# A change to a kernel

A Trainium2 kernel in raw Bass. Each change is traced through the code before it is run; then its result is given, and at the end why.

## The inputs

From the reference program:

~~~python
D_MODEL = 1024
BATCH = 1
SEQ = 1024
DEPTH = 1
DEC_BATCH = 1
DEC_SEQ = 32
PAST_LEN = 256
CHUNK = 64
N_HEADS_A = 16
N_KV_A = 2
HEAD_DIM_A = 64
GROUP_A = N_HEADS_A // N_KV_A
WINDOW = 128
WINDOW_CHUNKS = WINDOW // CHUNK
KV_WIN = min(WINDOW, PAST_LEN)
N_HEADS_B = 4
DQK_B = 128
DV_B = 256
D_FF = 2816
CONV_W = 3
LN_EPS = 1e-5
ALPHA = (2 * DEPTH) ** 0.25
BETA = (8 * DEPTH) ** -0.25
Q_A = N_HEADS_A * HEAD_DIM_A
KV_A_W = N_KV_A * HEAD_DIM_A
QK_B = N_HEADS_B * DQK_B
V_B = N_HEADS_B * DV_B
Z_PARTS = (Q_A, KV_A_W, KV_A_W, QK_B, QK_B, V_B, N_HEADS_B, N_HEADS_B, V_B, D_MODEL, D_MODEL)
Z_WIDTH = int(sum(Z_PARTS))
Z_OFFSETS = tuple(int(v) for v in np.cumsum(Z_PARTS)[:-1])
kernel_name = 'streaming_swa_mlstm_convffn_hybrid_step'
~~~

The reference program's inputs, by name, type and shape:

~~~text
x_prompt: float32 [1, 1024, 1024]
x_sample: float32 [1, 32, 1024]
cache_attn_k: float32 [1, 1, 128, 2, 64]
cache_attn_v: float32 [1, 1, 128, 2, 64]
state_mlstm_C: float32 [1, 1, 4, 256, 128]
state_mlstm_n: float32 [1, 1, 4, 128]
state_mlstm_m: float32 [1, 1, 4]
state_ffn_conv: float32 [1, 1, 2, 5632]
c_prompt: float32 [1, 1024]
c_sample: float32 [1, 1024]
w_ada: float32 [1, 1024, 6144]
b_ada: float32 [1, 6144]
w_in: float32 [1, 1024, 6408]
b_igate: float32 [1, 4]
b_fgate: float32 [1, 4]
attn_sinks: float32 [1, 16]
mlstm_norm_w: float32 [1, 1024]
w_proj_a: float32 [1, 1024, 1024]
w_proj_b: float32 [1, 1024, 1024]
w_out: float32 [1, 1024, 1024]
ln1_w: float32 [1, 1024]
ln1_b: float32 [1, 1024]
w_up: float32 [1, 1024, 5632]
b_up: float32 [1, 5632]
conv_w: float32 [1, 3, 5632]
conv_b: float32 [1, 5632]
w_down: float32 [1, 2816, 1024]
ln2_w: float32 [1, 1024]
ln2_b: float32 [1, 1024]
~~~

## The kernel

This version passes the check below. Parts that the changes do not touch are left out, as marked.

~~~python
from contextlib import ExitStack
import numpy as np
import concourse.bass as bass
from concourse import mybir
F32 = mybir.dt.float32
F32R = mybir.dt.float32r
ALU = mybir.AluOpType
ACT = mybir.ActivationFunctionType
AX = mybir.AxisListType
P = 128
D = 1024
KT = D // P
TP, TS = 1024, 32
# ... lines 14 to 16 left out
CH = 64
NCH = TP // CH
# ... lines 19 to 22 left out
NLC = TP // LC
UT = 5632 // P
FG = UT // 4
# ... lines 26 to 31 left out
P_ML = P_ATT + NCH + 1
# ... lines 33 to 35 left out
P_OUT = P_PB + KT
P_FFN = P_OUT + KT
LN1_STEPS = NT * KT // 2
N_PANEL = P_FFN + 6 * FG
M_LN1 = P_FFN
M_FFN = M_LN1 + 1
M_LN2 = M_FFN + 12 * FG
# ... lines 43 to 48 left out
def ml_part(c):
    if isinstance(c, int) and c >= NLC - 2:
        return PPC * (NLC - 2) + 2 * (c - NLC + 2), (0, 3, 6, 9, 12)
    return c * PPC, ((6, 9, 12, 15, 18) if isinstance(c, int) and c == 0 else (0, 5, 9, 14, 18))
def wait(eng, sem, v):
    if isinstance(v, int) and v <= 0:
        return
    eng.wait_ge(sem, v)
def build(nc, io):
    ctx = ExitStack()
    with ctx:
# ... lines 60 to 75 left out
        def after(name, shape, dt=F32):
# ... lines 77 to 144 left out
        fc = after("ffn_consts", [P, FG, 4, 8])
        cs = after("conv_out", [P, FG, 4, 4])
# ... lines 147 to 155 left out
        raw_used, split_begun, w_hi, w_ready, w_start = sem("raw_used"), sem("split_begun"), sem("w_hi"), sem("w_ready"), sem("w_start")
# ... lines 157 to 188 left out
        def hslot(q):
            return ST[:, (2 + q % 12 // 3) % 4, (q % 3) * NW:(q % 3 + 1) * NW]
        adaT_tmp = at("adaT_tmp", [P, 2, D], o_S + 8192)[:, :, :]
        def yb_stage(m):
            return (ST[:, 0, 0:T], ST[:, 1, 0:T]) if m % 2 == 0 else (XC[:, KT - 2, :], XC[:, KT - 1, :])
        def pieces(n):
            a, b = n * NW, (n + 1) * NW
            return [(a, b, 0)] if b <= TP else [(a, TP, 0), (TP, b, 1)]
        @block.sync
        def _(sp):
            def panel_pair(i):
                for s in range(2):
                    wait(sp, raw_used, 2 * i + s - 1)
                    sp.dma_start(raw[:, s, :], io["w_panels"][bass.ds(i * 2 + s, 1), :, :].rearrange("o p n -> p (o n)"))\
                      .then_inc(raw_in[s], 16)
            for m in range(KT):
                for i in range(2):
                    q = 2 * m + i
                    wait(sp, ada_used, q - KT + 1)
                    sp.dma_start(ada[:, q % KT, :], io["w_ada"][i * KT + m]).then_inc(ada_in[q % KT], 16)
# ... lines 209 to 215 stand in the diff
                    sp.wait_ge(y_rdy, 3 * n + i + 1)
                    sp.dma_start(io["y"][:, a:b, n * NW:(n + 1) * NW], XC[:, a:b, n * NW:(n + 1) * NW]).then_inc(y_out, 16)
            sp.wait_ge(y_out, 16 * 3 * NT)
        @block.gpsimd
        def _(pool):
            def split_pair(i, both=False):
                for s in range(2):
                    pool.wait_ge(raw_in[s], (i + 1) * 16)
                    if both and s:
# ... lines 225 to 231 stand in the diff
                    pool.wait_ge(w_hi, i * 2 + s + 1)
                    nc.gpsimd.tensor_tensor(whl[:, s, 1, :], raw[:, s, :], whl[:, s, 0, :].bitcast(F32), ALU.subtract)\
                      .then_inc(w_ready, 1)
# ... lines 235 to 241 stand in the diff
                n, k = divmod(q, KT)
                cols = slice(n * NW, (n + 1) * NW)
                pool.wait_ge(h2_hi, q + 1)
# ... lines 245 to 251 stand in the diff
                wait(pool, s1_add, k - 1)
                nc.gpsimd.tensor_tensor(lsum[:, 0, :], XC[:, 0, :] if k == 1 else lsum[:, 0, :], XC[:, k, :], ALU.add)\
                  .then_inc(s1_add, 1)
            k0 = LN2_CUTS[2]
            for n in range(NT):
                cols = slice(n * NW, (n + 1) * NW)
                pool.wait_ge(ln_bc, n + 1)
                nc.gpsimd.tensor_tensor(XC[:, k0:KT, cols], XC[:, k0:KT, cols], lsum[:, 0:1, cols].to_broadcast([P, KT - k0, NW]),
                                        ALU.mult).then_inc(ln_m, 1)
                pool.wait_ge(ln_m, n + 1)
                pool.wait_ge(ln_bn, n + 1)
                nc.gpsimd.tensor_tensor(XC[:, k0:KT, cols], XC[:, k0:KT, cols], lsum[:, 1:2, cols].to_broadcast([P, KT - k0, NW]),
                                        ALU.add).then_inc(ln_p, 1)
        @block.tensor
        def _(pe):
            mm = nc.tensor.matmul
            def gemm_half(p, slot, n, half, rhs):
                if n == 0 and half == 0:
                    pe.wait_ge(w_ready, p + 1)
                if half == 0:
# ... lines 272 to 284 left out
            for m in range(KT + 4):
# ... lines 286 to 293 left out
                    for i in range(2):
                        q = 2 * m + i
                        pe.wait_ge(ada_in[q % KT], (q // KT + 1) * 16)
                        for k in range(KT):
                            last = mm(px[0:2, 3, i * P:(i + 1) * P], silu[:, 1, k, :], ada[:, q % KT, k * P:(k + 1) * P],
                                      start=(k == 0), stop=(k == KT - 1))
                        last.then_inc(ada_used, 1)
                for p in range(2):
                    k = m - 2 - 2 * p
                    if not 0 <= k < KT:
                        continue
                    if p == 0:
                        pe.wait_ge(h_lo, k + 1)
                    if k == 0:
                        pe.wait_ge(w_ready, p + 1)
                    for j, (wi, xi) in enumerate(((0, 0), (0, 1), (1, 0))):
                        for n in range(NT):
                            last = mm((acc, px)[p][:, n, 0:NW], whl[:, p, wi, k * P:(k + 1) * P],
                                      XA[:, xi, k, n * NW:(n + 1) * NW], start=(k == 0 and j == 0),
                                      stop=(k == KT - 1 and j == 2))
                            if n == 0 and j == 0 and (p, k) in ((0, 0), (1, KT - 2)):
# ... lines 315 to 321 stand in the diff
            for p in range(KT, P_ATT):
                for n in range(NT):
                    gemm(p, p % 2, n, XA)
            def att_scores(c, a, par, g, w, kb):
                if g == 0:
                    pe.wait_ge(st_rdy, c + 1)
                wait(pe, s_used, a)
                if g == 0:
                    if w > kb:
                        nc.tensor.transpose(px[0:w - kb, 0, 384:512], vs[:, par, 0:w - kb], ident[:, :])
                    nc.tensor.transpose(px[0:kb, 1, 384:512], vs[:, par, w - kb:w], ident[:, :])
                for j in range(4):
                    last = mm(px[:, j // 2, (j % 2) * BAND:(j % 2) * BAND + w], qs[:, par, 4 * g + j, :], ks[:, par, g, 0:w],
                              start=True, stop=True, skip_group_check=True)
                last.then_inc(s_rdy, 1)
            def att_transpose(a, g, w, kb):
                pe.wait_ge(pn_rdy, a + 1)
                wait(pe, pt_rdy, a)
                for j in range(4):
                    if w > kb:
                        nc.tensor.transpose(px[0:w - kb, 2, j * P:(j + 1) * P], pb[:, g, j, 0:w - kb], ident[:, :])
# ... lines 343 to 352 left out
                    last = mm(out, vt[0:kb, par, 1, g * 64:g * 64 + 64], ptb[0:kb, :, 64 * e:64 * e + 64],
                              start=(w == kb), stop=True)
                last.then_inc(pv_rdy, 1)
            def att_chunk(c, par, w, kb, wp, kbp):
                slot = (P_ATT + par) % 2
                first = isinstance(c, int) and c == 0
                for g in range(2):
                    if first and g == 0:
                        for half in range(2):
                            gemm_half(P_ATT, slot, 0, half, XA)
                        att_scores(0, 0, 0, 0, w, kb)
                        gemm_half(P_ATT, slot, 1, 0, XA)
                        continue
                    before = (c * 2 - 1, 1 - par, 1, wp, kbp) if g == 0 else (c * 2, par, 0, w, kb)
                    att_scores(c, c * 2 + g, par, g, w, kb)
                    gemm_half(c + P_ATT, slot, *divmod(3 * g, 2), XA)
                    att_transpose(before[0], before[2], before[3], before[4])
                    gemm_half(c + P_ATT, slot, *divmod(3 * g + 1, 2), XA)
                    att_values(*before)
                    gemm_half(c + P_ATT, slot, *divmod(3 * g + 2, 2), XA)
            att_chunk(0, 0, CH, CH, 0, 0)
# ... lines 374 to 380 stand in the diff
            att_transpose(2 * NCH + 1, 1, WIN + TS, TS)
            att_values(2 * NCH + 1, 0, 1, WIN + TS, TS)
            for n in range(NT - 1):
                gemm(P_ML, P_ML % 2, n, XA)
            pe.wait_ge(row_d, 2)
            pe.wait_ge(ml_in, 16 * 3)
            for c in range(NLC + 1):
                L = LC if c < NLC else TS
                nc.tensor.transpose(px[0:L, 0, 4 * c:4 * c + 4], rowC[:, c * LC:c * LC + L], ident[0:HB, 0:HB])
                nc.tensor.transpose(px[0:L, 0, 64 + 4 * c:68 + 4 * c], rowM[:, c * LC:c * LC + L], ident[0:HB, 0:HB])
            for h in range(HB):
                last = mm(px[:, 0, 128 + 9 * h:137 + 9 * h], sel[:, h, :], mprow[:, :], start=True, stop=True)
            last.then_inc(row_p, 1)
            gemm(P_ML, P_ML % 2, NT - 1, XA)
            def ml_unit(c, r, par, h, L):
                u = c * 4 + h
                z = zc[:, par, :, :]
                smp = isinstance(c, int) and c == NLC
                q0, cuts = ml_part(c)
                part = list(range(cuts[h], cuts[h + 1]))
                def share(n):
                    for i in part[:n]:
                        b = i // 6
                        slot = (P_ML + b + (q0 if isinstance(c, int) else par)) % 2
# ... lines 405 to 408 left out
                if isinstance(c, int) and c == 0 and h == 0:
# ... lines 410 to 412 left out
                tok = slice(c * LC, c * LC + L) if isinstance(c, int) else bass.ds(c * LC, L)
# ... lines 414 to 417 left out
                nc.tensor.transpose(px[0:L, 1, 2 * P:3 * P], z[:, 9 + 2 * h, 0:L], ident[:, :]).then_inc(kvt_rdy, 1)
                share(2)
                pe.wait_ge(kv_rdy, u + 1)
                pe.wait_ge(p_rdy, u + 1)
                wait(pe, e_done, u)
                st = cst[:, 1 if smp else 0, h, :]
                mm(px[0:L, 2, 0:DV + 1], pt[0:L, 0:L], va[0:L, :], start=True, stop=False)
                mm(px[0:L, 2, 0:DV + 1], qg[:, 0:L], st, start=False, stop=True)
                mm(px[:, 3, 0:DV + 1], kw[0:L, :], va[0:L, :], start=True, stop=True).then_inc(nu_rdy, 1)
                share(1)
                if not (isinstance(c, int) and c == 0) and h in (1, 2):
                    ml_turn(c - 1, h - 1, LC)
                share(2)
            def ml_turn(c, b, L):
                if b == 0:
                    pe.wait_ge(hn_rdy, c + 1)
                wait(pe, ht_cp, c * 2 + b)
                for j in range(4):
                    last = nc.tensor.transpose(px[:, 4, j * P:j * P + L], hn[0:L, 2 * b + j // 2, (j % 2) * P:(j % 2) * P + P],
                                               ident[0:L, 0:L])
                last.then_inc(ht_rdy, 1)
# ... lines 439 to 445 stand in the diff
            for c in range(NLC - 2, NLC):
                for h in range(HB):
                    ml_unit(c, NLC // 2 - 1, c % 2, h, LC)
# ... lines 449 to 455 stand in the diff
            def gemm_first(p, rhs, ready):
                pe.wait_ge(w_ready, p + 1)
                for k in range(KT):
                    pe.wait_ge(ready, k + 1)
                    for j, (wi, xi) in enumerate(((0, 0), (0, 1), (1, 0))):
                        for n in range(NT):
                            if k == 0 and j == 0:
                                pe.wait_ge(acc_free[n], p)
                            last = mm(acc[:, n, 0:NW], whl[:, p % 2, wi, k * P:(k + 1) * P], rhs[:, xi, k, n * NW:(n + 1) * NW],
                                      start=(k == 0 and j == 0), stop=(k == KT - 1 and j == 2))
                            if k == 0 and j == 0 and n == 0:
                                last.then_inc(w_start, 1)
                            if k == KT - 1 and j == 2:
                                last.then_inc(acc_ready[n], 1)
            for n in range(NT):
                pe.wait_ge(ya_lo, KT * (n + 1))
                gemm(P_PA, P_PA % 2, n, XA)
            for b in range(2):
                ml_turn(NLC, b, TS)
            for n in range(NT):
                gemm(P_PA + 1, (P_PA + 1) % 2, n, XA)
# ... lines 477 to 526 left out
                                          start=(k == 0 and q == 0), stop=(k == 1 and q == 2))
                                if m % 4 == 0 and n == 0 and k == 0 and q == 0:
                                    last.then_inc(w_start, 1)
                        last.then_inc(acc_ready[n], 1)
            for n in range(NT):
                pe.wait_ge(h2_lo, KT * (n + 1))
                for i in range(2):
                    if n == 0:
                        pe.wait_ge(w_ready, P_FFN + i + 1)
                    if i == 0:
                        pe.wait_ge(acc_free[n], M_FFN)
                    for k in range(KT):
                        for j, (wi, xi) in enumerate(((0, 0), (0, 1), (1, 0))):
                            last = mm((acc, px)[i][:, n, 0:NW], whl[:, i, wi, k * P:(k + 1) * P], XA[:, xi, k, n * NW:(n + 1) * NW],
                                      start=(k == 0 and j == 0), stop=(k == KT - 1 and j == 2))
                            if k == 0 and j == 0 and (i, n) in ((0, 0), (1, NT - 1)):
                                last.then_inc(w_start, 1)
                    last.then_inc(acc_ready[n], 1)
            for i in range(2, 4):
                up(P_FFN + i, M_FFN + i, i)
            def ffn_iter(j, par):
# ... lines 548 to 554 stand in the diff
            ln_sum(1)
            ln_spread(M_LN2, 1)
        @block.scalar
        def _(act):
            A = nc.scalar.activation
            act.dma_start(small[:, :], io["small"]).then_inc(c_in, 16)
            act.dma_start(ident[:, :], io["ident"]).then_inc(c_in, 16)
            act.dma_start(ones[:, :], io["ones"]).then_inc(c_in, 16)
            act.wait_ge(c_in, 48)
            A(silu[:, 0, :, :], small[:, C_C:C_C + 16].rearrange("p (k s) -> p k s", s=2), ACT.Sigmoid).then_inc(sl_e, 1)
            for m in range(KT + 1):
                if m < KT:
                    act.wait_ge(ada_used, 2 * m + 2)
                    wait(act, ada_col, m - 1)
                    A(mrow[:, m % 2, :], px[0:2, 3, 0:2 * P], ACT.Copy).then_inc(ada_row, 1)
                if m >= 1:
                    act.wait_ge(h_tmp, m)
                    A(XA[:, 0, m - 1, :], ST[:, (m - 1) % 4, 0:T], ACT.Copy).then_inc(h_hi, 1)
            act.dma_start(sbc[:, :, :], io["c_bc"]).then_inc(cb_in, 16)
            for i in range(4):
                act.dma_start(adaT[:, i, :], io["w_adaT"][i]).then_inc(adaT_in[i], 16)
            act.wait_ge(ada_col, KT)
            act.dma_start(alibi[:, :, :], io["alibi"]).then_inc(kv_in, 16)
            act.dma_start(kk[:, :, TP:TP + WIN], io["k_cache"]).then_inc(kv_in, 16)
            act.dma_start(vv[:, TP:TP + WIN], io["v_cache"]).then_inc(kv_in, 16)
            def take(M, n, dsts, src=acc):
                act.wait_ge(acc_ready[n], M + 1)
                for dst, a, b in dsts:
                    last = A(dst, src[:, n, a:b], ACT.Copy)
                last.then_inc(acc_free[n], 1)
                return last
            def q_evac(m):
                for n in range(NT):
                    dst = XC[:, m, n * NW:(n + 1) * NW] if isinstance(m, int) else \
                        XC[:, bass.ds(m, 1), n * NW:(n + 1) * NW].rearrange("p o w -> p (o w)")
                    take(m, n, [(dst, 0, NW)], px if isinstance(m, int) and m == 1 else acc)
            def adaT_load(m, i):
                wait(act, adaT_used, m * 4 + i - 3)
                act.dma_start(adaT[:, i, :], io["w_adaT"][bass.ds(m * 4 + i, 1), :, :].rearrange("o p n -> p (o n)"))\
                   .then_inc(adaT_in[i], 16)
            act.wait_ge(cb_in, 16)
            act.wait_ge(h_lo, KT)
            A(adaT_tmp, sbc[:, :, :], ACT.Sigmoid).then_inc(sl_e, 1)
            q_evac(0)
# ... lines 599 to 605 stand in the diff
            for p in range(KT, P_ATT):
                row = vv[:, :] if p == P_ATT - 1 else kk[:, p - KT, :]
                for n in range(NT):
                    dst = []
                    for a, b, s in pieces(n):
                        o = WIN * s
                        dst.append((row[:, a + o:b + o], a - n * NW, b - n * NW))
                    take(p, n, dst)
            act.drain().then_inc(qkv_ev, 1)
            def att_stage(c, par, w):
                smp = isinstance(c, int) and c == NCH
                qn = TS if smp else CH
                lo = TP if smp else None
                if isinstance(c, int):
                    qsl = slice(c * CH, c * CH + qn)
                    lo = TP if smp else (c + 1) * CH - w
                    bsl = slice(lo, lo + w)
                else:
                    qsl = bass.ds(c * CH, qn)
                    bsl = bass.ds(c * CH + (CH - w), w)
                wait(act, s_rdy, c * 2 - 2)
# ... lines 627 to 650 left out
            def att_chunk(c, r, par, w, wp, kbp, wn):
                kb = TS if isinstance(c, int) and c == NCH else CH
# ... lines 653 to 660 left out
                att_exp(c * 2 + 1, 1, w)
                spill_take(c + P_ATT, 1, par)
                spill_take(c + P_ATT, 2, par)
                spill_store(c, par)
            act.wait_ge(ada_ev, 1)
            att_stage(0, 0, CH)
            act.wait_ge(qkv_ev, 1)
            act.wait_ge(kv_in, 48)
            for j in range(2):
                for s, a in ((0, TP - WIN), (1, TP + TS)):
                    act.dma_start(io["k_out"][j, s], kk[0:64, j, a:a + WIN]).then_inc(kv_out, 16)
                    act.dma_start(io["v_out"][j, s], vv[64 * j:64 * j + 64, a:a + WIN]).then_inc(kv_out, 16)
            att_chunk(0, 0, 0, CH, 0, 0, 2 * CH)
            att_chunk(1, 0, 1, 2 * CH, CH, CH, BAND)
            act.wait_ge(sp_out[0], 16)
            act.dma_start(rowI, io["zs"][0, 0:HB, :]).then_inc(g_in, 16)
            act.dma_start(rowF, io["zs"][0, HB:2 * HB, :]).then_inc(g_in, 16)
            act.dma_start(rowE[:, :], io["rmask"]).then_inc(g_in, 16)
            att_chunk(2, 1, 0, BAND, 2 * CH, CH, BAND)
            act.wait_ge(g_in, 48)
            A(rowC[:, :], rowF, ACT.Abs, bias=small[0:HB, C_BF:C_BF + 1])
# ... lines 682 to 688 stand in the diff
            A(rowD[:, :], rowD[:, :], ACT.Ln).then_inc(row_a, 1)
            att_chunk(NCH - 2, NCH // 2 - 1, 0, BAND, BAND, CH, BAND)
            att_chunk(NCH - 1, NCH // 2 - 1, 1, BAND, BAND, CH, WIN + TS)
            att_chunk(NCH, NCH // 2, 0, WIN + TS, BAND, CH, 0)
            att_ptake(2 * NCH + 1, WIN + TS, TS)
            act.wait_ge(o_used, 2 * NCH + 2)
            act.wait_ge(sp_out[0], 16 * 9)
            act.wait_ge(sp_out[1], 16 * 8)
            act.wait_ge(kv_out, 16 * 8)
            act.dma_start(sel[:, :, :], io["sel"]).then_inc(ml_in, 16)
            act.dma_start(cmask[:, :], io["cmask"]).then_inc(ml_in, 16)
            act.dma_start(cst[:, 1, :, :], io["c_state"]).then_inc(ml_in, 16)
            def load_chunk(c, par, L):
                tok = slice(c * LC, c * LC + L) if isinstance(c, int) else bass.ds(c * LC, L)
                act.dma_start(zc[:, par, :, 0:L], io["zs"][1:17, :, tok].rearrange("q p t -> p q t")).then_inc(zc_in[par], 16)
            def ml_spill(c, r, par, b, n):
                q0 = ml_part(c)[0]
                if isinstance(c, int):
                    slot = (Q_O + q0 + b) % 2
                    earlier = (Q_O + q0 + b) // 2
                else:
# ... lines 710 to 729 left out
            def ml_unit(c, r, par, h, L):
                u = c * 4 + h
                smp = isinstance(c, int) and c == NLC
                first = isinstance(c, int) and c == 0
                act.wait_ge(d_rdy, u + 1)
                A(wd[0:L, 0:L], wd[0:L, 0:L], ACT.Exp)
                bias = mp_c[:, h, c:c + 1] if isinstance(c, int) else mp_c[:, h, bass.ds(c, 1)]
# ... lines 737 to 744 left out
                if h in (1, 2) and not first:
                    ml_turn(c - 1, h - 1, LC)
                if h == 1 and not smp:
                    wait(act, nu_rdy, c * 4)
                    load_chunk(c + 1, 1 - par, TS if isinstance(c, int) and c == NLC - 1 else LC)
                if smp and h == HB - 1:
                    ya_round(0)
                if h == 3:
                    act.wait_ge(var_rdy, c + 1)
                    A(rstd[0:L, :], rstd[0:L, :], ACT.Sqrt).then_inc(sd_rdy, 1)
                q0, cuts = ml_part(c)
                for i in range(cuts[h], cuts[h + 1]):
                    if i % 2:
                        ml_spill(c, r, par, i // 6, (i % 6) // 2)
            def ml_turn(c, b, L):
                act.wait_ge(ht_rdy, c * 2 + b + 1)
                if b == 0:
                    wait(act, hs_out, c * 16)
                A(hT[:, 4 * b:4 * b + 4, 0:L], px[:, 4, :].rearrange("p (j q) -> p j q", j=4)[:, :, 0:L], ACT.Copy).then_inc(ht_cp, 1)
                if b == 1:
                    act.wait_ge(ht_cp, c * 2 + 2)
                    tok = slice(c * LC, c * LC + L) if isinstance(c, int) else bass.ds(c * LC, L)
                    act.dma_start(io["hs"][:, :, tok].rearrange("j p t -> p j t"), hT[:, :, 0:L]).then_inc(hs_out, 16)
            act.wait_ge(row_v, 3)
# ... lines 769 to 775 stand in the diff
            for c in range(NLC - 2, NLC):
                for h in range(HB):
                    ml_unit(c, NLC // 2 - 1, c % 2, h, LC)
            for h in range(HB):
                ml_unit(NLC, NLC // 2, 0, h, TS)
            def load_gate(q0, m, s, used):
                wait(act, gt_used, used)
                act.dma_start(ST[:, 2 + s, 0:T], io["zs"][q0 + m]).then_inc(gt_in[s], 16)
            ya_round(1)
            act.wait_ge(sp_out[0], 16 * (Q_GA // 2 + 1))
            act.wait_ge(sp_out[1], 16 * (Q_GA // 2 + 1))
            for m in range(2):
                load_gate(Q_GA, m, m, 0)
            ya_round(2)
            for m in range(2):
                act.wait_ge(gt_in[m], 16)
                A(ST[:, 2 + m, 0:T], ST[:, 2 + m, 0:T], ACT.Sigmoid).then_inc(gt_rdy, 1)
            for b in range(2):
                ml_turn(NLC, b, TS)
            act.wait_ge(e_done, 4 * NLC + 4)
            act.dma_start(io["c_out"].rearrange("s p h v -> p s h v"), cst[:, :, :, :]).then_inc(st_out, 16)
# ... lines 797 to 809 left out
            for kind, m in BRANCH_ORDER:
# ... lines 811 to 814 left out
                elif kind == "g":
# ... lines 816 to 866 left out
            def fgroup(j):
                return fc[:, j, :, :] if isinstance(j, int) else fc[:, bass.ds(j, 1), :, :].rearrange("p o a b -> p (o a) b")
            def ffn_up(j, M, par, i):
                src = px if isinstance(j, int) and j == 0 and i == 1 else acc
# ... lines 871 to 877 left out
                    last.then_inc(acc_free[n], 1)
                act.drain().then_inc(u_rdy, 1)
                wait(act, fa_lo, j * 2)
                A(ST[:, i, 0:CW], ub[:, i, 2:UW], ACT.Identity, scale=fca[:, i, 3:4], bias=fca[:, i, 4:5]).then_inc(cv_a, 1)
            def ffn_gelu(j, i):
                act.wait_ge(cv_d, j * 4 + i + 1)
                A(ST[:, i, 0:CW], ST[:, i, 0:CW], ACT.Gelu_apprx_tanh).then_inc(gl_rdy, 1)
            def ffn_round(j, par):
                for t in range(2):
                    act.wait_ge(pr_rdy, j * 2 + t + 1)
                    A(fa[:, par, 0, t, 0:TP], ST[:, t, 0:TP], ACT.Copy)
                    A(fa[:, par, 0, t, TP:T], ST[:, t, TP + 2:CW], ACT.Copy).then_inc(fa_hi, 1)
            def ffn_group(j, M, par):
                A(fca[:, :, :], fgroup(j), ACT.Copy)
                act.drain()
                for i in range(4):
                    ffn_up(j, M + i, par, i)
                    if i == 3:
                        ffn_gelu(j, 2)
                ffn_gelu(j, 3)
                ffn_round(j, par)
# ... lines 899 to 905 stand in the diff
            act.dma_start(io["cs_out"], cs[:, :, :, :]).then_inc(cs_out, 16)
            for k in range(KT):
                squares(1, k)
            ln_sqrt(1)
            for n in range(NT):
                act.wait_ge(acc_ready[n], M_LN2 + 1)
                A(lsum[:, 1, n * NW:(n + 1) * NW], acc[:, n, 0:NW], ACT.Copy).then_inc(ln_bn, 1)
            for n in range(NT):
                for i, (a, b) in enumerate(zip(LN2_CUTS[0:3], LN2_CUTS[1:4])):
                    if i < 2:
                        act.wait_ge(ln_t, LN1_STEPS + 2 * n + i + 1)
                    else:
                        act.wait_ge(ln_p, n + 1)
                    for k in range(a, b):
                        part = XC[:, k, n * NW:(n + 1) * NW]
                        last = A(part, part, ACT.Identity, scale=small[:, C_L2W + k:C_L2W + k + 1],
                                 bias=small[:, C_L2B + k:C_L2B + k + 1])
                    last.then_inc(y_rdy, 1)
            act.wait_ge(cs_out, 17)
        @block.vector
        def _(dve):
# ... lines 927 to 943 left out
                dve.drain()
                dve.wait_ge(x_in[m], 16)
                for a, b, s in ((0, TP, 0), (TP, T, 1)):
                    last = V.tensor_scalar(ST[:, m % 4, a:b], XC[:, m, a:b], mod[:, 1, m, s:s + 1], mod[:, 0, m, s:s + 1],
                                           ALU.mult, ALU.add)
                last.then_inc(h_tmp, 1)
                h_low(m)
            dve.wait_ge(sl_e, 2)
            V.tensor_tensor(sbc[:, :, :], sbc[:, :, :], adaT_tmp, ALU.mult)
            dve.drain()
            modf = mod[:, :, :, :].rearrange("p i m s -> p (i m) s")
            def ada_four(m):
                for i in range(4):
                    dve.wait_ge(adaT_in[i], (m + 1) * 16)
                    for s in range(2):
                        V.tensor_tensor_reduce(adaT_tmp[:, s, :], adaT[:, i, :], sbc[:, s, :], 1.0, 0.0, ALU.mult, ALU.add,
                                                      ast[:, i, s:s + 1])
                    dve.drain().then_inc(adaT_used, 1)
                at4 = slice(16 + 4 * m, 20 + 4 * m) if isinstance(m, int) else bass.ds(m * 4 + 16, 4)
                bt4 = slice(C_BADA + 16 + 4 * m, C_BADA + 20 + 4 * m) if isinstance(m, int) else bass.ds(m * 4 + (C_BADA + 16), 4)
# ... lines 964 to 970 stand in the diff
            dve.drain().then_inc(ada_ev, 1)
            for k in range(KT):
                w, b = small[:, C_L1W + k:C_L1W + k + 1], small[:, C_L1B + k:C_L1B + k + 1]
                for s in range(2):
                    V.tensor_scalar(der[:, s, k:k + 1], w, mod[:, 4, k, s:s + 1], None, ALU.mult)
                    V.tensor_scalar(der[:, 2 + s, k:k + 1], b, mod[:, 4, k, s:s + 1], mod[:, 3, k, s:s + 1], ALU.mult, ALU.add)
            V.tensor_scalar(der[:, 4, :], small[:, C_L1W:C_L1W + KT], ALPHA, None, ALU.mult)
            V.tensor_scalar(der[:, 5, :], small[:, C_L1B:C_L1B + KT], ALPHA, None, ALU.mult)
            dve.drain()
            def att_max(c, a, par, g, w, kb):
                dve.wait_ge(s_rdy, a + 1)
                wait(dve, tr_rdy, a - 1)
                for b in range(2):
                    V.tensor_tensor(pb[:, g, 2 * b:2 * b + 2, 0:w],
                                    px[:, b, 0:2 * BAND].rearrange("p (j w) -> p j w", j=2)[:, :, 0:w],
                                    alibi[:, 4 * g + 2 * b:4 * g + 2 * b + 2, alo(c, w):alo(c, w) + w], ALU.add)
                if g == 0:
                    wait(dve, pv_rdy, a - 2)
                    if w > kb:
                        V.tensor_copy(vt[0:w - kb, par, 0, :], px[0:w - kb, 0, 384:512])
# ... lines 991 to 999 left out
            def alo(c, w):
                return 0 if isinstance(c, int) and c == NCH else BAND - w
# ... lines 1002 to 1009 left out
            def att_take(c, a, g):
                dve.wait_ge(pv_rdy, a + 1)
                n = TS if isinstance(c, int) and c == NCH else CH
                tok = slice(c * CH, c * CH + n) if isinstance(c, int) else bass.ds(c * CH, n)
                V.tensor_copy(XC[:, 4 * g:4 * g + 4, tok], px[:, 4, 0:4 * CH].rearrange("p (j q) -> p j q", j=4)[:, :, 0:n])\
                 .then_inc(o_used, 1)
            def att_chunk(c, par, w, wp):
                kb = TS if isinstance(c, int) and c == NCH else CH
                att_max(c, c * 2, par, 0, w, kb)
                if wp:
                    att_take(c - 1, c * 2 - 1, 1)
                att_norm(c * 2, 0, w)
                att_max(c, c * 2 + 1, par, 1, w, kb)
                att_take(c, c * 2, 0)
                att_norm(c * 2 + 1, 1, w)
            dve.wait_ge(kv_in, 48)
            att_chunk(0, 0, CH, 0)
            att_chunk(1, 1, 2 * CH, CH)
            att_chunk(2, 0, BAND, 2 * CH)
            att_chunk(3, 1, BAND, BAND)
            dve.wait_ge(row_a, 1)
            V.tensor_scalar(rowD[:, :], rowC[:, :], 1.0, None, ALU.add)
            V.tensor_scalar(rowF, rowF, small[0:HB, C_BF:C_BF + 1], 0.0, ALU.add, ALU.min)
            V.tensor_scalar(rowI, rowI, small[0:HB, C_BI:C_BI + 1], None, ALU.add)
            dve.drain()
# ... lines 1035 to 1041 stand in the diff
            dve.drain()
            V.tensor_tensor(rowC[:, :], rowC[:, :], rowD[:, :], ALU.add)
            dve.drain()
            V.tensor_tensor(rowF, rowF, rowC[:, :], ALU.subtract)
            dve.drain()
            V.tensor_tensor_scan(rowD[:, :], rowE[:, :], rowF, 0.0, ALU.mult, ALU.add)
            V.tensor_tensor_scan(rowM[:, 0:TP], rowF[:, 0:TP], rowI[:, 0:TP], 0.0, ALU.add, ALU.max)
            V.tensor_tensor_scan(rowM[:, TP:T], rowF[:, TP:T], rowI[:, TP:T], small[0:HB, C_M0:C_M0 + 1], ALU.add, ALU.max)
            att_chunk(NCH, 0, WIN + TS, BAND)
            V.tensor_tensor(rowC[:, :], rowI, rowD[:, :], ALU.subtract)
            V.tensor_tensor(rowR[:, :], rowD[:, :], rowM[:, :], ALU.subtract)
            att_take(NCH, 2 * NCH + 1, 1)
            V.memset(mprow[:, 0:1], 0.0)
            V.tensor_copy(mprow[:, NLC:NLC + 1], small[0:HB, C_M0:C_M0 + 1])
            V.memset(va[:, DV:DV + 1], 1.0)
            V.memset(cst[:, 0, :, :], 0.0)
            dve.drain()
            V.tensor_copy(mprow[:, 1:NLC], rowM[:, 0:TP].rearrange("p (c l) -> p c l", l=LC)[:, 0:NLC - 1, LC - 1])
            dve.drain().then_inc(row_d, 1)
            dve.wait_ge(row_p, 1)
            dve.wait_ge(ml_in, 48)
# ... lines 1063 to 1075 left out
            def ml_unit(c, par, h, L):
                u = c * 4 + h
                ci = c if isinstance(c, int) else None
# ... lines 1079 to 1098 left out
                V.tensor_tensor(dn[0:L, 0:1], dn[0:L, 0:1], px[0:L, 2, DV:DV + 1], ALU.max)
                dve.drain()
                V.reciprocal(dn[0:L, 1:2], dn[0:L, 0:1])
                dve.drain()
                V.tensor_scalar(hh[0:L, h, :], px[0:L, 2, 0:DV], dn[0:L, 1:2], None, ALU.mult)
                dve.drain().then_inc(e_done, 1)
                V.bn_stats(bst[0:L, h, :], hh[0:L, h, :])
                dve.drain()
                V.bn_aggr(mv[0:L, h, :], bst[0:L, h, :])
                if h == HB - 1:
                    dve.drain()
                    V.tensor_scalar(rstd[0:L, :], mv[0:L, :, 1], EPS, None, ALU.add).then_inc(var_rdy, 1)
            def ml_norm(c, L):
                dve.wait_ge(sd_rdy, c + 1)
                wait(dve, ht_rdy, c * 2)
                V.reciprocal(rstd[0:L, :], rstd[0:L, :])
                dve.drain()
                for h in range(HB):
                    last = V.tensor_scalar(hn[0:L, h, :], hh[0:L, h, :], mv[0:L, h, 0:1], rstd[0:L, h:h + 1],
                                           ALU.subtract, ALU.mult)
                dve.drain().then_inc(hn_rdy, 1)
# ... lines 1120 to 1126 stand in the diff
            for h in range(HB):
                ml_unit(NLC, 0, h, TS)
            for n in range(1, NT):
                ya_low(n)
            ml_norm(NLC, TS)
            dve.drain()
            for kind, m in BRANCH_ORDER:
                if kind == "a":
                    dve.wait_ge(gt_rdy, m + 1)
                    if m == KT - 2:
                        dve.wait_ge(yb_lo, KT)
                    for n in range(NT):
                        dve.wait_ge(acc_ready[n], P_PA + m + 1)
                        V.tensor_tensor(XC[:, m, n * NW:(n + 1) * NW], acc[:, n, 0:NW], ST[:, 2 + m % 2, n * NW:(n + 1) * NW],
                                        ALU.mult).then_inc(acc_free[n], 1)
                    dve.drain().then_inc(gt_used, 1)
                elif kind == "y":
                    og, hn_m = yb_stage(m)
                    dve.wait_ge(hn_in[m % 2], 16 * (m // 2 + 1))
                    dve.wait_ge(sg_rdy, m + 1)
                    V.scalar_tensor_tensor(og, og, small[:, C_NW + m:C_NW + m + 1], hn_m, ALU.mult, ALU.mult).then_inc(yb_rdy, 1)
# ... lines 1148 to 1235 left out
            def fgroup(j):
                return fc[:, j, :, :] if isinstance(j, int) else fc[:, bass.ds(j, 1), :, :].rearrange("p o a b -> p (o a) b")
            def cout(j, i, a):
                return cs[:, j, i, a:a + 2] if isinstance(j, int) else \
# ... lines 1240 to 1272 left out
                ffn_take(M, 0)
                ffn_conv(j, 3, split=True)
                ffn_take(M, 1)
                ffn_conv_end(3)
                ffn_take(M, 2)
                ffn_take(M, 3)
                ffn_prod(j, 0)
                ffn_take(M, 4)
                ffn_prod(j, 1)
                ffn_take(M, 5)
                ffn_low(j, par, 0)
                ffn_take(M, 6)
                ffn_take(M, 7)
                ffn_low(j, par, 1)
            dve.wait_ge(fc_in, 16)
            V.memset(ub[:, :, 0:2], 0.0)
            V.tensor_copy(fcd[:, :, :], fgroup(0))
            dve.drain()
            for i in range(4):
                ffn_conv(0, i)
            for t in range(2):
# ... lines 1294 to 1300 stand in the diff
            for m in range(KT):
                ffn_take(M_FFN + 12 * FG - 8, m)
                dve.drain().then_inc(r_rdy, 1)
                if m >= 2:
                    ln_add_square(1, m - 1)
            dve.wait_ge(s1_add, KT - 2)
            ln_add(KT - 1)
            dve.drain()
            ln_add_square(1, KT - 1)
            ln_scales(1)
            for n in range(NT):
                cols = slice(n * NW, (n + 1) * NW)
                dve.wait_ge(ln_r, NT + n + 1)
                V.tensor_copy(lsum[:, 0, cols], px[:, n, 0:NW]).then_inc(ln_bc, 1)
                dve.drain()
                k1 = LN2_CUTS[2]
                V.tensor_tensor(XC[:, 0:k1, cols], XC[:, 0:k1, cols], lsum[:, 0:1, cols].to_broadcast([P, k1, NW]), ALU.mult)
                dve.drain()
                dve.wait_ge(ln_bn, n + 1)
                for a, b in zip(LN2_CUTS[0:2], LN2_CUTS[1:3]):
                    V.tensor_tensor(XC[:, a:b, cols], XC[:, a:b, cols], lsum[:, 1:2, cols].to_broadcast([P, b - a, NW]), ALU.add)\
                     .then_inc(ln_t, 1)
IN_SHAPES = {
    "w_panels": (N_PANEL, P, D), "w_ada": (16, P, D), "w_adaT": (32, P, D), "c_bc": (P, 2, D),
    "x": (P, KT, T), "small": (P, N_SMALL), "ident": (P, P), "ones": (P, P),
    "alibi": (P, 8, BAND), "k_cache": (P, 2, WIN), "v_cache": (P, WIN), "rmask": (HB, T), "sel": (HB, HB, P), "cmask": (P, P),
    "c_state": (P, HB, DV + 1), "ffn_consts": (P, FG, 4, 8),
}
OUT_SHAPES = {
    "y": (P, KT, T), "k_out": (2, 2, 64, WIN), "v_out": (2, 2, 64, WIN), "c_out": (2, P, HB, DV + 1), "m_out": (2, HB, 1),
    "cs_out": (P, FG, 4, 4),
# ... lines 1332 to 1335 left out
def kernel(**inputs):
# ... lines 1337 to 1346 left out
    dn = a["w_down"][0].reshape(FG, 2, P, 2, 4, P).transpose(0, 3, 2, 4, 1, 5).reshape(FG, 2, P, D)
# ... lines 1348 to 1352 left out
    for j in range(1, FG):
        ffn += up4(j) + [dn[j - 1, 0], dn[j - 1, 1]]
    ffn += [dn[FG - 1, 0], dn[FG - 1, 1]]
# ... lines 1356 to 1380 left out
    ffn_consts = fcn.reshape(2, FG, 2, P, 8).transpose(3, 1, 0, 2, 4).reshape(P, FG, 4, 8)
# ... lines 1382 to 1413 left out
    cso = o["cs_out"].reshape(P, FG, 2, 2, 4).transpose(4, 2, 1, 3, 0).reshape(4, UT * P)
# ... lines 1415 to 1420 left out
~~~

## The check

Each version is built for the chip and then run in the instruction-level simulator with its race detector on. The run must end, and the outputs must be finite and agree with the reference within bounds. A version can fail by a data race, a semaphore race, a deadlock, NaN or inf, wrong values, a read of memory that it has not written, or a refusal by the build. The simulator fills memory that was never written with NaN and refuses most reads of bytes that still belong to an earlier tile.

## Change 1, to the kernel above

~~~diff
--- before.py
+++ after.py
@@ -209,7 +209,7 @@
                 sp.dma_start(XC[:, m, :], io["x"][:, m, :]).then_inc(x_in[m], 16)
                 if m == 1:
                     panel_pair(0)
-            with sp.Fori(1, N_PANEL // 2) as i:
+            for i in range(1, N_PANEL // 2):
                 panel_pair(i)
             for n in range(NT):
                 for i, (a, b) in enumerate(zip(LN2_CUTS[0:3], LN2_CUTS[1:4])):
@@ -225,7 +225,7 @@
                         pool.wait_ge(acc_ready[NT - 1], M_LN1)
                     elif both:
                         pool.wait_ge(w_start, P_FFN)
-                    elif not isinstance(i, int):
+                    elif i:
                         pool.wait_ge(w_start, i * 2 + s)
                     pool.sem_inc(split_begun, 1)
                     nc.gpsimd.tensor_copy(whl[:, s, 0, :], raw[:, s, :]).then_inc(w_hi, 1)
@@ -235,7 +235,7 @@
                     pool.wait_ge(w_ready, i * 2 + s + 1)
                     pool.sem_inc(raw_used, 1)
             split_pair(0)
-            with pool.Fori(1, P_FFN // 2) as i:
+            for i in range(1, P_FFN // 2):
                 split_pair(i)
             split_pair(P_FFN // 2, both=True)
             for q in range(NT * KT):
@@ -245,7 +245,7 @@
                 if k % 4 == 3:
                     pool.wait_ge(h2_d, q // 4 + 1)
                 nc.gpsimd.tensor_tensor(XA[:, 1, k, cols], hslot(q), XA[:, 0, k, cols].bitcast(F32), ALU.subtract).then_inc(h2_lo, 1)
-            with pool.Fori(P_FFN // 2 + 1, N_PANEL // 2) as i:
+            for i in range(P_FFN // 2 + 1, N_PANEL // 2):
                 split_pair(i)
             for k in range(1, KT - 1):
                 pool.wait_ge(r_rdy, KT + k + 1)
@@ -315,7 +315,7 @@
                                 last.then_inc(w_start, 1)
                             if k == KT - 1 and j == 2:
                                 last.then_inc(acc_ready[n], 1)
-            with pe.Fori(1, KT // 2) as i:
+            for i in range(1, KT // 2):
                 for s in range(2):
                     for n in range(NT):
                         gemm(i * 2 + s, s, n, XA)
@@ -374,7 +374,7 @@
             att_chunk(1, 1, 2 * CH, CH, CH, CH)
             att_chunk(2, 0, BAND, CH, 2 * CH, CH)
             att_chunk(3, 1, BAND, CH, BAND, CH)
-            with pe.Fori(2, NCH // 2) as i:
+            for i in range(2, NCH // 2):
                 att_chunk(i * 2, 0, BAND, CH, BAND, CH)
                 att_chunk(i * 2 + 1, 1, BAND, CH, BAND, CH)
             att_chunk(NCH, 0, WIN + TS, TS, BAND, CH)
@@ -439,7 +439,7 @@
             for c in range(2):
                 for h in range(HB):
                     ml_unit(c, 0, c, h, LC)
-            with pe.Fori(1, NLC // 2 - 1) as i:
+            for i in range(1, NLC // 2 - 1):
                 for par in range(2):
                     for h in range(HB):
                         ml_unit(i * 2 + par, i, par, h, LC)
@@ -449,7 +449,7 @@
             for h in range(HB):
                 ml_unit(NLC, NLC // 2, 0, h, TS)
             def panels8(p0, rhs, first=0):
-                with pe.Fori(first, KT // 2) as i:
+                for i in range(first, KT // 2):
                     for s in range(2):
                         for n in range(NT):
                             gemm(i * 2 + (p0 + s), (p0 + s) % 2, n, rhs)
@@ -548,7 +548,7 @@
                 for i in range(4):
                     up(j * 6 + (P_FFN - 2 + i), j * 12 + (M_FFN - 8 + i), i)
                 down(j * 6 + (P_FFN + 2), j * 12 + (M_FFN - 4), 1 - par, j - 1)
-            with pe.Fori(0, (FG - 1) // 2) as i:
+            for i in range(0, (FG - 1) // 2):
                 ffn_iter(i * 2 + 1, 1)
                 ffn_iter(i * 2 + 2, 0)
             down(P_FFN + 6 * FG - 2, M_FFN + 12 * FG - 8, 0, FG - 1)
@@ -599,7 +599,7 @@
             q_evac(1)
             for i in range(4):
                 adaT_load(1, i)
-            with act.Fori(2, KT) as m:
+            for m in range(2, KT):
                 q_evac(m)
                 for i in range(4):
                     adaT_load(m, i)
@@ -682,7 +682,7 @@
             act.drain()
             A(rowC[:, :], rowC[:, :], ACT.Exp, scale=-1.0).then_inc(row_a, 1)
             att_chunk(3, 1, 1, BAND, BAND, CH, BAND)
-            with act.Fori(2, NCH // 2 - 1) as i:
+            for i in range(2, NCH // 2 - 1):
                 att_chunk(i * 2, i, 0, BAND, BAND, CH, BAND)
                 att_chunk(i * 2 + 1, i, 1, BAND, BAND, CH, BAND)
             act.wait_ge(row_d, 1)
@@ -769,7 +769,7 @@
             for c in range(2):
                 for h in range(HB):
                     ml_unit(c, 0, c, h, LC)
-            with act.Fori(1, NLC // 2 - 1) as i:
+            for i in range(1, NLC // 2 - 1):
                 for par in range(2):
                     for h in range(HB):
                         ml_unit(i * 2 + par, i, par, h, LC)
@@ -899,7 +899,7 @@
             act.wait_ge(fc_in, 16)
             act.wait_ge(h2_lo, NT * KT)
             ffn_group(0, M_FFN, 0)
-            with act.Fori(0, (FG - 1) // 2) as i:
+            for i in range(0, (FG - 1) // 2):
                 ffn_group(i * 2 + 1, i * 24 + (M_FFN + 4), 1)
                 ffn_group(i * 2 + 2, i * 24 + (M_FFN + 16), 0)
             act.wait_ge(cs_out, 1)
@@ -964,7 +964,7 @@
                 V.tensor_tensor(modf[:, at4, :], ast[:, :, :], small[:, bt4].unsqueeze(2).to_broadcast([P, 4, 2]), ALU.add)
                 dve.drain()
             ada_four(0)
-            with dve.Fori(1, KT) as m:
+            for m in range(1, KT):
                 ada_four(m)
             V.tensor_scalar(mod[:, 4, :, :], mod[:, 4, :, :], 1.0, None, ALU.add)
             V.memset(qs[:, :, :, :], 0.0)
@@ -1035,7 +1035,7 @@
             V.tensor_scalar(rowR[:, :], rowD[:, :], -1.0, None, ALU.add).then_inc(row_d, 1)
             dve.drain()
             V.tensor_tensor(rowC[:, :], rowC[:, :], rowR[:, :], ALU.subtract)
-            with dve.Fori(2, NCH // 2) as i:
+            for i in range(2, NCH // 2):
                 att_chunk(i * 2, 0, BAND, BAND)
                 att_chunk(i * 2 + 1, 1, BAND, BAND)
             dve.wait_ge(row_a, 2)
@@ -1120,7 +1120,7 @@
             for c in range(2):
                 for h in range(HB):
                     ml_unit(c, c, h, LC)
-            with dve.Fori(1, NLC // 2) as i:
+            for i in range(1, NLC // 2):
                 for par in range(2):
                     for h in range(HB):
                         ml_unit(i * 2 + par, par, h, LC)
@@ -1294,7 +1294,7 @@
                 ffn_prod(0, t)
             for t in range(2):
                 ffn_low(0, 0, t)
-            with dve.Fori(0, (FG - 1) // 2) as i:
+            for i in range(0, (FG - 1) // 2):
                 ffn_iter(i * 2 + 1, 1, i * 24 + (M_FFN + 8))
                 ffn_iter(i * 2 + 2, 0, i * 24 + (M_FFN + 20))
             dve.drain().then_inc(cs_out, 1)
~~~

### Trace

1. The diff, in order, without judgement.
- sync: the panel loop over `raw` slots 0 and 1, `raw_used`, `raw_in`.
- gpsimd: `elif not isinstance(i, int)` becomes `elif i`, on `w_start`. Two split loops, on `whl`, `w_hi`, `w_ready`, `raw_used`.
- tensor: loops for the q panels, attention chunks 4 to 15, mLSTM chunks 2 to 5, `panels8`, and the FFN. PSUM `acc` and `px` are involved.
- scalar: loops for q evacuation with `adaT`, attention chunks, mLSTM chunks, FFN groups.
- vector: `ada_four` 1 to 7, attention chunks 4 to 15, mLSTM chunks 2 to 7, FFN groups 1 to 10.
Every register index becomes a Python integer. No buffer, shape or semaphore is added.

2. The gpsimd condition. Could a wait vanish or appear? The calls are `split_pair(0)`, loop values from 1, and one call with `both=True`. For i = 0, the old test was false because 0 is an int; `elif i` is false too, so neither version waits. For i = 1, s = 0 the old form waited for `w_start` at 2; the new one does the same. For i = `P_FFN // 2`, the branches `both and s` and `elif both` come first, so `elif i` is never reached. In the second loop i starts at `P_FFN // 2 + 1`, which is nonzero. Had the old `isinstance` test stayed, the waits would have gone; the edited line keeps them.

3. Trip counts. `NCH` = 16, and `FG` = 44 // 4 = 11. `NLC` follows from `px[:, 0, 128 + 9 * h:137 + 9 * h]`, nine columns for `mprow`, whose last used column is `NLC`; so `NLC` = 8 and `LC` = 128. The tensor and scalar mLSTM loops cover i = 1, 2 and c = 2 to 5, then `range(NLC - 2, NLC)` gives 6 and 7. Vector covers i = 1 to 3, c = 2 to 7. Each range has the bounds of its `Fori`, so no chunk is skipped or repeated.

4. sync `panel_pair`. At i = 1, s = 0 the wait is `raw_used` at 1, at s = 1 it is 2. At i = 5 they are 9 and 10. The last is i = `N_PANEL // 2 - 1`, waits `N_PANEL - 3` and `N_PANEL - 2`. `bass.ds(i * 2 + s, 1)` was already called with an integer for i = 0, so the form and the shape [P, D] are legal. Each slot has its own `raw_in[s]`, and the release of the previous user of that slot precedes the reuse, so the loads stay ordered.

5. Integer branches in attention. Does a test for int now pick a different range? In scalar `att_stage`, the integer form is `lo = (c + 1) * CH - w`. For c = 4 and a band w this is 5·64 − w; the register form gives `c * CH + (CH - w)` = 256 + 64 − w, the same. `qsl` is 256 to 320 either way. On c = 15 both give 16·64 − w. `first` on tensor needs c == 0; `smp` needs c == 16. `alo` returns 0 only at c == 16. `att_take` selects `slice(c * CH, c * CH + n)`, n = 64, equal to `bass.ds`. For c = 4, g = 0, `before` is (7, 1, 1, BAND, CH), as in the loop. Closed on the visible lines.

6. `ml_part`. Could an integer c take the short schedule early? The condition is `c >= NLC - 2`, so 6. Tensor and scalar loops stop at 5. For c = 2 the result is `c * PPC` with cuts (0, 5, 9, 14, 18), as for a register, since `c == 0` is false. Vector, which passes 6 and 7 as integers now, has no visible use of `ml_part`.

7. The weight slot in tensor `ml_unit`: `(P_ML + b + (q0 if isinstance(c, int) else par)) % 2`. The integer branch is now used in the middle. With 18 shares at six per panel, `PPC` = 3. c = 2: q0 = 6, parity 0, par 0. c = 3: q0 = 9, parity 1, par 1. c = 5: q0 = 15, parity 1, par 1. The slot agrees with the register branch, so each gemm reads the `whl` half that gpsimd wrote for that panel.

8. `ml_spill` picks `slot = (Q_O + q0 + b) % 2` and `earlier = (Q_O + q0 + b) // 2`. For c = 2, b = 0, 1, 2 the index runs Q_O + 6, 7, 8, alternating, so `earlier` counts previous stores on that slot parity. The register branch is left out, but the integer formula counts panels directly and already served c = 0, 1, 6, 7.

9. Other integer selections. `q_evac`: `px if isinstance(m, int) and m == 1 else acc`; m = 2 to 7 gives `acc`, and the destination slice equals the `bass.ds` one. `ffn_up`: `px` only when j == 0 and i == 1; j is 1 to 10. `fgroup(j)` gives [P, 4, 8] in both forms, already used at j = 0. `cout` integer gives two columns of `cs[:, j, i]`. `ada_four(7)`: columns 44 to 48 of `modf`, the last four of a five-entry by eight `mod`, in bounds. `mp_c[:, h, c:c + 1]` reaches c = 5 in this loop, inside nine columns.

10. FFN counters. Tensor at j = 1: panels `P_FFN + 4` to `+ 7`, M from `M_FFN + 4`. Scalar i = 0 gives `M_FFN + 4`; vector `M_FFN + 8`, which is the down group. At j = 10: tensor M = `M_FFN + 112`, scalar 4·24 + 16 = 112. Vector 96 + 20 = 116, and tensor down is 120 − 4 = 116. The engines agree.

11. Did the loop edge itself order anything? The Trainium skill (VectorE: DVE Perf Modes) warns that a same-engine read after write needs a semaphore or an intervening operation, since the pipeline flush does not make the data visible. The edges to inspect are par 1 to par 0. In attention, chunk 1 followed by chunk 2 crosses that edge in straight code before any loop, with the same body. mLSTM chunk 1 to loop entry runs the same `ml_unit` sequence. `ada_four` ends in `dve.drain()`. In FFN the scalar group begins with a write of `fca` followed by `act.drain()`. The remaining inner lines of `ffn_conv` and the vector `ffn_iter` are left out. Nothing visible relies on a branch.

12. PSUM. Could shorter issue time produce a bank conflict? The skill's page "PSUM — Partial Sum Buffer" requires bank guards between engines. The reuse of `acc` depends on `acc_free[n]` and `acc_ready[n]`, with thresholds unchanged; `px` in attention and mLSTM is passed by semaphores that include `s_rdy`, `s_used`, `pv_rdy`, `e_done`, `nu_rdy`. These bound the order irrespective of speed. Variable bindings of `i` and `m` are the same names as under the `with` form, and the nested helpers take them as arguments.

13. Weighing. The change is an unrolling with the same ranges and thresholds. The riskiest altered access is the tensor read of `whl` through the integer slot branch in chunks 2 to 5, closed by `PPC` = 3, which makes the parity of q0 equal par. Left-out integer branches in vector `ml_unit` (`ci`) and in the FFN helpers leave some doubt. The forecast is that the version passes.

Verdict before the run: it passes the check (chance of passing: 88 in 100).

### Result

The version passed the check. It also gave the right result on a Trainium2 chip.

## Why change 1 passed

A near version failed with a data race:

~~~text
RaceCondition: Single-core race (core 0)
WRITE(w_hilo_50) without proper synchronization with prior op READ(w_hilo_50) which is PE instruction #85, but this WRITE is only synchronized with PE instructions through #79.
Prior Instruction I-1640 :  PE Matmult out=[dt.float32@acc_set+1024:[[1536, 128], [1, 352]]] in=[dt.float32r@x_hilo_a_51_set+10208:[[16896, 128], [1, 352]], dt.float32r@w_hilo_50_set+128:[[4096, 128], [1, 128]]] start_tensor_calc=False stop_tensor_calc=False tile_size=(128, 128) tile_position=(0, 0) 
Current Instruction I-471 :  PL TensorCopy out=[dt.float32r@w_hilo_50_set:[[4096, 128], [1, 1024]]] in=[dt.float32@w_raw_49_set:[[2048, 128], [1, 1024]]]  update:S[w_hi]++1
~~~

From that version to this one:

~~~diff
--- before.py
+++ after.py
@@ -226,5 +226,5 @@
                     elif both:
                         pool.wait_ge(w_start, P_FFN)
-                    elif not isinstance(i, int):
+                    elif i:
                         pool.wait_ge(w_start, i * 2 + s)
                     pool.sem_inc(split_begun, 1)
~~~

The easiest place to break was the guard on reusing `whl`. Before the change, `elif not isinstance(i, int)` turned on `pool.wait_ge(w_start, i * 2 + s)` only for a register index. Unrolling makes every `i` an int, so the old test would drop the wait in both split loops. `elif i:` keeps it for every `i` of the two loops, and `split_pair(0)` still needs none.

The near version differs only in that line. Its message shows the Pool copy into slot 0 of `whl` against PE read #85 of the same slot, with ordering only through #79. The read's offsets fit `k` = 1, `xi` = 1, `n` = 2. The pair is likely panel 0 against the split of panel 2.

With the wait, that split needs `w_start` at 2. The second increment comes from `(p, k)` = `(1, KT - 2)`, issued at `m` = 10, after panel 0's last matmuls at `m` = 9. The Trainium skill (TensorE: Matmul & The Clock Gate) says matmuls complete in program order, so the reads are over. The remaining `raw_in`, `w_hi`, `w_ready` and `raw_used` waits do not express that PE has finished reading a slot. The rule, from code and message: one engine's overwrite of a slot that another engine reads must be ordered after that engine's last read of the old data.

The trace in hindsight. The forecast was right. Step 2 decided it: it said that with the old test "the waits would have gone", and the near version's race shows this. It did not follow `w_start` to its increments on PE.

Step 9 is false in "the last four of a five-entry by eight `mod`". Five by eight is 40 columns, while `ada_four(7)` writes 44 up to 48; `modf` needs 48, six entries of eight, as 16 `w_ada` and 32 `w_adaT` blocks also give.

Step 5 is false in "`alo` returns 0 only at c == 16": chunks 4 to 15 pass `w` = `BAND`, so `BAND - w` is 0 there too. Only the special branch is limited to c == 16, and both index forms give the same value.

Step 7 inferred `PPC` = 3 because its definition is left out. Steps 8, 11 and 12 rest partly on left-out branches and waits. The pass settles those doubts for the simulator, and the correct chip run shows no harm there.

To carry over. When a register loop is unrolled in Python, check each `isinstance(i, int)` test that guards a wait, and confirm the wait before a buffer slot is overwritten still runs for every trip that reuses the slot.
